# A change to a kernel

A Trainium2 kernel in Tile for eight cores. Each change is traced through the code before it is run; then its result is given, and at the end why.

## The inputs

From the reference program:

~~~python
D_MODEL = 1024
BATCH = 1
SEQ = 128
DEPTH = 1
DEC_BATCH = 1
DEC_SEQ = 2048
PAST_LEN = 128
GRID_W = 64
D_MIX = D_MODEL
A_W = D_MIX // 4
B_W = D_MIX // 4
B_GROUPS = 4
B_HD = B_W // B_GROUPS
CHUNK = 128
C_W = D_MIX // 2
C_HEADS = 8
C_HD = C_W // C_HEADS
WIN_ROWS = 8
WIN_COLS = 16
Q_BLOCK = WIN_COLS
K_BLOCK = 2 * WIN_COLS
N_COL_BLOCKS = GRID_W // Q_BLOCK
CONV_K = 3
ALPHA = (2 * DEPTH) ** 0.25
BETA = (8 * DEPTH) ** -0.25
ATTN_SCALE = C_HD ** -0.5
NEG_INF = -1e30
_BRANCH_WIDTHS = (A_W, A_W, A_W, A_W, B_W, B_W, B_W, C_W, C_W, C_W, C_W)
IN_W = sum(_BRANCH_WIDTHS)
SPLIT_POINTS = tuple(sum(_BRANCH_WIDTHS[:i + 1]) for i in range(len(_BRANCH_WIDTHS) - 1))
kernel_name = "hybrid_dit_conv_gmlp_natten_step"
_first_inputs = setup_float32
_narrow_inputs = setup_float32
~~~

The reference program's inputs, by name, type and shape, before any split over the cores:

~~~text
x_prompt: bfloat16 [1, 128, 1024]
x_sample: bfloat16 [1, 2048, 1024]
cache_k: bfloat16 [1, 1, 128, 8, 64]
cache_v: bfloat16 [1, 1, 128, 8, 64]
c: bfloat16 [1, 1024]
c_ctx: bfloat16 [1024]
w_ada: bfloat16 [1, 1024, 3072]
b_ada: bfloat16 [1, 3072]
w_in: bfloat16 [1, 1024, 3840]
conv_w: bfloat16 [1, 3, 256]
gmlp_ln_g: bfloat16 [1, 256]
gmlp_ln_b: bfloat16 [1, 256]
w_spatial: bfloat16 [1, 4, 128, 128]
b_spatial: bfloat16 [1, 4, 128]
rpb: bfloat16 [1, 8, 15, 31]
w_out: bfloat16 [1, 1024, 1024]
ln_g: bfloat16 [1, 1024]
ln_b: bfloat16 [1, 1024]
~~~

## The kernel

This version passes the check below. Parts that the changes do not touch are left out, as marked.

~~~python
import numpy as np
import ml_dtypes
import concourse.bass as bass
from concourse import mybir
from concourse.libnrt import PhysicalAddress
from concourse.replica_groups import get_dma_mask_from_physical, logical_to_physical_core_id
BF = mybir.dt.bfloat16
F32 = mybir.dt.float32
ALU = mybir.AluOpType
ACT = mybir.ActivationFunctionType
NEG = -1e30
ALPHA = 2 ** 0.25
SHARD = ("core_a", "core_b", "hbm")
def input_shard_spec():
    return {"w_ada": (None, None, SHARD), "b_ada": (None, SHARD)}
def _tables():
    offs = [0, -8, -8, -16]
    g = np.zeros((62, 4, 2, 47), np.float32)
    for h2 in range(2):
        for t in range(31):
            for j in range(4):
                for v in range(47):
# ... lines 23 to 54 left out
def kernel(tc, ins, outs):
    nc = tc.nc
    P = 128
# ... lines 58 to 75 left out
    with sb as sb, wk as wk, pmm as pmm, ps_s as ps_s, ps_t as ps_t, ps_v as ps_v:
        def T(shape, dt=BF, name=None, pool=sb, **kw):
            return pool.tile(shape, dt, name=name, **kw)
        def mmps():
            return pmm.tile([P, 512], F32, name="mm")
        mhalf = T([P, 1], F32, name="mhalf")
        nc.vector.memset(mhalf[:], -0.5)
        QB = T([P, 4, 4, 4, 2, 16], name="QB")
        QP = T([P, 4, 2, 16], name="QP")
        BM = T([P, 4, 4, 512], name="BM")
# ... lines 86 to 104 left out
        x1 = T([P, 1024], name="x1")
# ... lines 106 to 127 left out
        for hp in range(4):
# ... lines 129 to 132 left out
        W = {}
        wdma = {}
        def load_w(nm, c0, n, slot):
            W[nm] = T([P, 8, n], name=slot)
            wdma[nm] = nc.sync.dma_start(out=W[nm][:], in_=win[:, :, c0:c0 + n])
# ... lines 138 to 145 left out
        def loads1():
            nc.sync.dma_start(out=ck[:], in_=ins["cache_k"][0, 0].rearrange("l h d -> l (h d)"))
            nc.sync.dma_start(out=wsp[:], in_=ins["w_spatial"][0].rearrange("g p q -> p g q"))
            for g in range(4):
                nc.sync.dma_start(out=wso[g * 16:(g + 1) * 16, :], in_=ins["w_spatial"][0, g, bass.ds(pid * 16, 16), :])
            load_w("q", 1792, 512, "w2")
            load_w("v", 1280, 256, "wv")
# ... lines 153 to 164 left out
        def load_wo(h, slot):
            wo[h] = T([P, 8, 512], name=slot)
            nc.sync.dma_start(out=wo[h][:], in_=ins["w_out"][0].rearrange("(k p) c -> p k c", p=P)[:, :, h * 512:(h + 1) * 512])
        def loads2():
            load_w("gc", 3328, 512, "w0")
            nc.sync.dma_start(out=cv[:], in_=ins["cache_v"][0, 0].rearrange("l h d -> l (h d)"))
            nc.sync.dma_start(out=lngb[:], in_=ins["gmlp_ln_g"][0, :].partition_broadcast(P))
            nc.sync.dma_start(out=lnbb[:], in_=ins["gmlp_ln_b"][0, :].partition_broadcast(P))
            load_w("gb", 1536, 256, "wgb")
        def loads3():
            load_w("u", 1024, 256, "wu")
            load_wo(0, "w3")
            load_w("a1", 0, 512, "w1")
            for c2 in range(2):
                nc.sync.dma_start(out=cw[:, c2, :], in_=ins["conv_w"][0, :, c2 * 128:(c2 + 1) * 128].rearrange("k c -> c k"),
                                  allow_slow_non_contiguous=True)
            nc.sync.dma_start(out=bsb[:], in_=ins["b_spatial"][:, :, :])
            nc.sync.dma_start(out=bso[:], in_=ins["b_spatial"][:, :, bass.ds(pid * 16, 16)])
            nc.sync.dma_start(out=pair[:], in_=c_pair[:, :].rearrange("p (a b) -> p a b", a=2))
        def loads4():
            for dst, src in ((lng2, "ln_g"), (lnb2, "ln_b")):
                for h in range(2):
                    nc.sync.dma_start(out=dst[h * 64:(h + 1) * 64, :], in_=ins[src][0, h * 512:(h + 1) * 512].partition_broadcast(64))
            for dst, src in ((lngp, "ln_g"), (lnbp, "ln_b")):
                for h in range(4):
                    nc.sync.dma_start(out=dst[h * 32:(h + 1) * 32, :], in_=ins[src][0, h * 256:(h + 1) * 256].partition_broadcast(32))
        every = T([P, 8, 6], F32, name="every")
        ev = every[:].rearrange("p r (b t) -> p (r b) t", t=2)
        evp = T([P, 1280], name="evp")
        KW = T([P, 3, 4, 256], name="KW")
        VB = T([P, 3, 4, 512], name="VB")
        recv = nc.dram_tensor("recv_buf", [4, 8, P, 512], BF)
        recvp = nc.dram_tensor("recvp_buf", [8, P, 256], BF)
        eps = 1e-5
        magic = float(0x5F3759DF + 1)
        I32 = mybir.dt.int32
        def rsqrt_dve(x, name):
            y = T([P, 1], F32, name="y_" + name, pool=wk)
            t = T([P, 1], F32, name="t_" + name, pool=wk)
            yi = y[:].bitcast(I32)
            nc.vector.tensor_scalar(out=yi, in0=x.bitcast(I32), scalar1=1, scalar2=-1, op0=ALU.logical_shift_right, op1=ALU.bitwise_xor)
            nc.vector.tensor_scalar(out=yi, in0=yi, scalar1=magic, scalar2=0.0, op0=ALU.add, op1=ALU.add)
            for _ in range(2):
                nc.vector.scalar_tensor_tensor(out=t[:], in0=y[:], scalar=x, in1=y[:], op0=ALU.mult, op1=ALU.mult)
                nc.vector.tensor_scalar(out=t[:], in0=t[:], scalar1=-0.5, scalar2=1.5, op0=ALU.mult, op1=ALU.add)
                nc.vector.tensor_tensor(out=y[:], in0=y[:], in1=t[:], op=ALU.mult)
            return y
        last_pow = [None]
        def rstd_of(mv, n, name):
            r = T([P, 1], F32, name="rstd_" + name, pool=wk)
            nc.vector.tensor_scalar(out=mv[:n, 1:2], in0=mv[:n, 1:2], scalar1=eps, scalar2=0.0, op0=ALU.add, op1=ALU.add)
            last_pow[0] = nc.gpsimd.tensor_tensor(out=r[:n], in0=mv[:n, 1:2], in1=mhalf[:n], op=ALU.pow).ins
            return r
        def stats(src, n, width, name):
            k = max(1, width // 512)
            st = T([P, k, 6], F32, name="st_" + name, pool=wk)
            for i in range(k):
                w = width // k
                nc.vector.bn_stats(out=st[:n, i, :], in_=src[:n, i * w:(i + 1) * w])
            mv = T([P, 2], F32, name="mv_" + name, pool=wk)
            nc.vector.bn_aggr(out=mv[:n], in_=st[:n].rearrange("p a b -> p (a b)"))
            return mv
        with tc.collective(replica_groups=[list(range(8))], sems=10,
                           shared_outs=[every[:].rearrange("p a b -> p (a b)"), evp[:], KW[:].rearrange("p a b c -> p (a b c)"),
                                        VB[:].rearrange("p a b c -> p (a b c)"),
                                        recv[:, :, :, :], recvp[:, :, :]]) as cc:
            s_mod, s_p, s_k, s_v = cc.sems[:4]
            s_out = cc.sems[4:10]
            def arms(fn, eng=(mybir.EngineType.Pool,)):
                for arm in tc.SwitchCoreId(list(eng), n=128):
                    rank = arm.logical % 8
                    def send(dst, src, sem, r):
                        ph = logical_to_physical_core_id(arm.logical - rank + r, arm.node_id_4)
                        pa = PhysicalAddress.from_phys(ph, node_id=arm.node_id_4)
                        mask = get_dma_mask_from_physical(arm.pa.phys, ph)
                        cc.remote_dma(dst, src, remote_sem=sem, pid=pa.pnc, routing_id=pa.rid, dma_engine_mask=mask)
                    def incs(r):
                        ph = logical_to_physical_core_id(arm.logical - rank + r, arm.node_id_4)
                        return bin(get_dma_mask_from_physical(ph, arm.pa.phys)).count("1")
                    fn(rank, send, incs)
            man = tc.manual_schedule(engines={mybir.EngineType.DVE, mybir.EngineType.Pool, mybir.EngineType.PE})
            man.__enter__()
            rT = T([63, 60], name="rT")
            nc.vector.memset(rT[:], 1.0)
            ctf = T([P, 2, 8], F32, name="ctf")
            nc.scalar.activation(ctf[:], ct[:], ACT.Tanh, scale=0.5)
            nc.vector.scalar_tensor_tensor(out=ctf[:], in0=ctf[:], scalar=1.0, in1=ct[:], op0=ALU.add, op1=ALU.mult)
            nc.vector.tensor_scalar(out=sct[:].rearrange("p k t -> p t k"), in0=ctf[:], scalar1=0.5, scalar2=0.0, op0=ALU.mult, op1=ALU.add)
            pm = [mmps() for _ in range(3)]
            for b in range(3):
                nc.tensor.matmul(pm[b][:, 0:2], lhsT=bada[:, b * 128:(b + 1) * 128], rhs=one2[:, 0:2], start=True, stop=False)
            for kt in range(8):
                for b in range(3):
                    nc.tensor.matmul(pm[b][:, 0:2], lhsT=wada[:, kt, b * 128:(b + 1) * 128], rhs=sct[:, kt, :], start=False, stop=(kt == 7))
            mod = T([P, 6], F32, name="mod")
            edge = T([P, 2], F32, name="edge")
            cw2 = T([P, 2, 3], F32, name="cw2")
            xT = T([P, 8, 276], name="xT")
            xns, mvs, rs_ = {}, {}, {}
            def xstat(idx, xt, n, mid=None, tail=True):
                st = T([P, 2, 6], F32, name="st_x", pool=wk, bufs=3)
                nc.vector.bn_stats(out=st[:n, 0, :], in_=xt[:n, 0:512])
                if mid:
                    mid()
                nc.vector.bn_stats(out=st[:n, 1, :], in_=xt[:n, 512:1024])
                if not tail:
                    return st
                xaggr(idx, st, n)
            def xaggr(idx, st, n):
                mv = T([P, 2], F32, name="mv_x", pool=wk, bufs=3)
                nc.vector.bn_aggr(out=mv[:n], in_=st[:n].rearrange("p a b -> p (a b)"))
                nc.vector.tensor_scalar(out=mv[:n, 1:2], in0=mv[:n, 1:2], scalar1=eps, scalar2=0.0, op0=ALU.add, op1=ALU.add)
                mvs[idx] = mv
            def xpow(idx, n):
                r = T([P, 1], F32, name="rx", pool=wk, bufs=3)
                nc.gpsimd.tensor_tensor(out=r[:n], in0=mvs[idx][:n, 1:2], in1=mhalf[:n], op=ALU.pow)
                rs_[idx] = r
            def xnorm(idx, xt, n, step=8):
                xn = T([P, 1024], name="xn", pool=wk, bufs=3)
                nc.vector.tensor_scalar(out=xn[:n], in0=xt[:n], scalar1=mvs[idx][:n, 0:1], scalar2=rs_[idx][:n], op0=ALU.subtract, op1=ALU.mult)
                out = []
                for a in range(0, 8, step):
                    pt = ps_t.tile([P, 1024], BF, name="pt")
                    for kt in range(a, a + step):
                        nc.tensor.transpose(pt[:, (kt - a) * n:(kt - a + 1) * n], xn[:n, kt * 128:(kt + 1) * 128], ident[:n, :n])
                    out.append(pt[:, :step * n].rearrange("p (k t) -> p k t", k=step))
                return out
            def modops():
                for b in range(3):
                    mi = nc.vector.tensor_copy(mod[:, 2 * b:2 * b + 2], pm[b][:, 0:2])
                k2 = nc.sync.dma_start(out=W["k"][:, 4:8, :], in_=win[:, 4:8, 2304:2816])
                load_w("vv", 2816, 512, "w1")
                for d in (k2, wdma["vv"]):
                    tc.add_manual_dep(d.ins, mi.ins.name, mybir.DependencyInfo(mybir.DependencyClass.Sync, mybir.DependencyReason.DATA), reason="pace")
                with tc.issue_after(wdma["vv"].ins):
                    loads1()
            xstat(0, x0, P)
            xpow(0, P)
            sq = T([P, 2], F32, name="sq")
            junk = T([P, 1024], name="junk")
            nc.scalar.activation(junk[:], x1[:], ACT.Copy, accum_out=sq[:, 0:1])
            nc.scalar.activation(junk[:], x1[:], ACT.Square, accum_out=sq[:, 1:2])
            st2 = T([P, 2, 6], F32, name="st_x", pool=wk, bufs=3)
            v, = xnorm(0, x0, P)
            warm = ps_v.tile([P, 512], F32, name="pv")
            def keep_warm(n):
                for _ in range(n):
                    nc.tensor.matmul(warm[:], lhsT=x0[:, 0:128], rhs=x0[:, 0:512], start=True, stop=True)
            keep_warm(2)
            nc.scalar.activation(xT[:, :, 1:129], v, ACT.Copy)
            m1 = T([P, 2], F32, name="m1")
            nc.vector.tensor_scalar(out=m1[:], in0=sq[:], scalar1=1.0 / 1024, scalar2=0.0, op0=ALU.mult, op1=ALU.add)
            nc.vector.scalar_tensor_tensor(out=m1[:, 1:2], in0=m1[:, 0:1], scalar=m1[:, 0:1], in1=m1[:, 1:2], op0=ALU.mult, op1=ALU.subtract)
            nc.vector.tensor_scalar(out=m1[:, 1:2], in0=m1[:, 1:2], scalar1=-1.0, scalar2=eps, op0=ALU.mult, op1=ALU.add)
            mvs[1] = m1
            xpow(1, P)
            modops()
            inc = cc.remote_dma_broadcast_einops(every[:], mod[:], remote_sem=s_mod, repeat="R p f -> S p R f")
            nc.vector.bn_stats(out=st2[:20, 0, :], in_=x2[:, 0:512])
            va, vb = xnorm(1, x1, P, 4)
            keep_warm(4)
            nc.scalar.activation(xT[:, 0:4, 129:257], va, ACT.Copy)
            nc.vector.bn_stats(out=st2[:20, 1, :], in_=x2[:, 512:1024])
            xaggr(2, st2, 20)
            xpow(2, 20)
            nc.vector.tensor_copy(xT[:, 4:8, 129:257], vb)
            v2, = xnorm(2, x2, 20)
            cc.wait_inc(s_mod, inc, acquire=[every[:].rearrange("p a b -> p (a b)")])
            man.__exit__(None, None, None)
            nc.vector.tensor_scalar(out=ev[:, 8:16, :], in0=ev[:, 8:16, :], scalar1=1.0, scalar2=0.0, op0=ALU.add, op1=ALU.add)
            modc = ev
            hT = T([P, 8, 276], name="hT")
            def hmain(kt):
                if kt not in (2, 5):
                    nc.vector.tensor_scalar(out=hT[:, kt, 1:257], in0=xT[:, kt, 1:257], scalar1=modc[:, 8 + kt, 1:2], scalar2=modc[:, kt, 1:2], op0=ALU.mult, op1=ALU.add)
                else:
                    nc.scalar.activation(hT[:, kt, 1:257], xT[:, kt, 1:257], ACT.Identity, scale=modc[:, 8 + kt, 1:2], bias=modc[:, kt, 1:2])
            hh = T([P, 8, 20], F32, name="hh")
            man = tc.manual_schedule(engines={mybir.EngineType.DVE})
            man.__enter__()
            for kt in (0, 1, 2, 3):
                hmain(kt)
            nc.vector.tensor_tensor(out=hh[:, :, 0:2], in0=v2[:, :, 0:2], in1=modc[:, 8:16, 1:2].to_broadcast([P, 8, 2]), op=ALU.mult)
            nc.vector.tensor_tensor(out=hh[:, :, 2:20], in0=v2[:, :, 2:20], in1=modc[:, 8:16, 0:1].to_broadcast([P, 8, 18]), op=ALU.mult)
            nc.vector.tensor_tensor(out=hT[:, :, 258:276], in0=hh[:, :, 2:20], in1=modc[:, 0:8, 0:1].to_broadcast([P, 8, 18]), op=ALU.add)
            nc.vector.tensor_tensor(out=hT[:, :, 0:258:257], in0=hh[:, :, 0:2], in1=modc[:, 0:8, 1:2].to_broadcast([P, 8, 2]), op=ALU.add)
            for kt in (4, 5, 6, 7):
                hmain(kt)
            man.__exit__(None, None, None)
            hV = T([P, 2, 8, P], name="hV")
            for half in range(2):
                hv = nc.vector.tensor_copy(hV[:, half].rearrange("p k (r c) -> p k r c", r=4),
                                      hT[:, :, 1:257].rearrange("p k (r c) -> p k r c", r=4)[:, :, :, half * 32:half * 32 + 32])
            last_mm = [None]
            def chmaj(w, c0, lo, n):
                p = mmps()
                for kt in range(8):
                    mm = nc.tensor.matmul(p[:, :n], lhsT=w[:, kt, c0:c0 + 128], rhs=hT[:, kt, lo:lo + n], start=(kt == 0), stop=(kt == 7))
                last_mm[0] = mm.ins
                return p
            kvT = T([P, 10, 16], name="kvT")
            TB = T([P, 60, 32], name="TB")
            def bias_tables():
                with tc.issue_after(hv.ins):
                    nc.vector.tensor_copy(gt[0:62].rearrange("p k (a q) -> p k a q", q=16), gsrc)
                scope = tc.issue_after(last_mm[0])
                scope.__enter__()
                ptr = ps_v.tile([P, 1024], BF, name="pv")
                nc.tensor.transpose(ptr[:62, :60], rp[:].rearrange("p a b -> p (a b)"), ident[:60, :60])
                nc.scalar.activation(rT[0:62, :], ptr[:62, :60], ACT.Copy)
                for kg in range(4):
                    pb = mmps()
                    for k8 in range(8):
                        kc = kg * 8 + k8
                        nc.tensor.matmul(pb[:, k8 * 60:(k8 + 1) * 60], lhsT=gt[:, 31 - kc, :], rhs=rT[:], start=True, stop=True)
                    nc.scalar.activation(TB[:, :, kg * 8:(kg + 1) * 8].rearrange("p r k -> p k r"),
                                         pb[:, :480].rearrange("p (k r) -> p k r", k=8), ACT.Copy)
                scope.__exit__(None, None, None)
            for hp in range(4):
                p = chmaj(W["k"], hp * 128, 1, 274)
                nc.scalar.activation(KW[:, 1, hp, :], p[:, 0:256], ACT.Copy)
                nc.vector.tensor_copy(kvT[:, hp, :], p[:, 258:274])
            k_last = last_mm[0]
            bias_tables()
            def send_k(rank, send, incs):
                src = KW[:, 1].rearrange("p a b -> p (a b)")
                send(KW[:, 0].rearrange("p a b -> p (a b)"), src, s_k, (rank + 1) % 8)
                send(KW[:, 2].rearrange("p a b -> p (a b)"), src, s_k, (rank + 7) % 8)
            arms(send_k)
            with tc.issue_after(wdma["q"].ins):
                loads2()
            for half in range(2):
                p = mmps()
                for kt in range(8):
                    nc.tensor.matmul(p[:, :512], lhsT=hV[:, half, kt, :], rhs=W["vv"][:, kt, :], start=(kt == 0), stop=(kt == 7))
                nc.scalar.activation(VB[:, 1, 3 * half, :], p[:, :512], ACT.Copy)
            for jj in range(2):
                p = mmps()
                for half in range(2):
                    nc.tensor.matmul(p[:, :512], lhsT=perm[:, jj, half, :], rhs=VB[:, 1, 3 * half, :], start=(half == 0), stop=(half == 1))
                nc.scalar.activation(VB[:, 1, 1 + jj, :], p[:, :512], ACT.Copy)
            def bm_op(eng, i, hp):
                return eng.tensor_tensor(
                    out=BM[:, i, hp, 0:384].rearrange("p (b c) -> p b c", b=12),
                    in0=TB[:, hp * 15 + 3 - i:hp * 15 + 15 - i, :],
                    in1=rm[:, i, :].unsqueeze(2).to_broadcast([P, 12, 32]), op=ALU.add)
            with tc.issue_after(hv.ins):
                for i in range(2):
                    for hp in range(4):
                        bmi = bm_op(nc.vector, i, hp)
            for hp in range(4):
                bm_op(nc.gpsimd, 3, hp)
            def send_v(rank, send, incs):
                src = VB[:, 1].rearrange("p a b -> p (a b)")
                send(VB[:, 0].rearrange("p a b -> p (a b)"), src, s_v, (rank + 1) % 8)
                send(VB[:, 2].rearrange("p a b -> p (a b)"), src, s_v, (rank + 7) % 8)
            arms(send_v)
            for hp in range(4):
                p = chmaj(W["q"], hp * 128, 1, 274)
                for h2 in range(2):
                    sl = slice(h2 * 64, h2 * 64 + 64)
                    qbi = nc.scalar.mul(QB[sl, hp, :, :, h2, :].rearrange("p i j q -> p (i j) q"),
                                  p[sl, 0:256].rearrange("p (a q) -> p a q", q=16), 0.125)
                for h2 in range(2):
                    sl = slice(h2 * 64, h2 * 64 + 64)
                    if hp == 1 and h2 == 0:
                        q1 = qbi
                    qpi = nc.vector.tensor_scalar(out=QP[sl, hp, h2, :], in0=p[sl, 258:274], scalar1=0.125, scalar2=0.0, op0=ALU.mult, op1=ALU.add)
            with tc.issue_after(qpi.ins):
                for hp in range(4):
                    bm_op(nc.vector, 2, hp)
            with tc.issue_after(wdma["gb"].ins):
                loads3()
            tc.add_manual_dep(wdma["u"].ins, q1.ins.name, mybir.DependencyInfo(mybir.DependencyClass.Sync, mybir.DependencyReason.DATA), reason="pace")
            ckT = T([P, 4, P], name="ckT")
            scope = tc.issue_after(k_last)
            scope.__enter__()
            ptc = ps_t.tile([P, 1024], BF, name="pt")
            for hp in range(4):
                nc.tensor.transpose(ptc[:, hp * 128:(hp + 1) * 128], ck[:, hp * 128:(hp + 1) * 128], ident[:])
            for g in range(4):
                nc.tensor.transpose(ptc[:, 512 + g * 128:640 + g * 128], wsp[:, g, :], ident[:])
            nc.scalar.activation(ckT[:], ptc[:, :512].rearrange("p (a b) -> p a b", a=4), ACT.Copy)
            wsT = T([P, 4, P], name="wsT")
            nc.scalar.activation(wsT[:], ptc[:, 512:].rearrange("p (a b) -> p a b", a=4), ACT.Copy)
            pto = ps_t.tile([P, 1024], BF, name="pt")
            nc.tensor.transpose(pto[:, :64], wso[:], ident[:64, :64])
# ... lines 452 to 460 left out
            def gates():
                for half in range(2):
                    p = mmps()
                    for q4 in range(4):
                        for hl in range(2):
                            nc.tensor.matmul(p[:, q4 * 128:q4 * 128 + 128], lhsT=ghl[:, hl, half * 4 + q4, 1:2].to_broadcast([P, 128]), rhs=ident, start=(hl == 0), stop=(hl == 1))
                    nc.scalar.activation(gate[:, half * 512:half * 512 + 512], p[:, :512], ACT.Copy, scale=1.0 / ALPHA)
                p = mmps()
                for q4 in range(4):
                    for e in range(2):
                        for hl in range(2):
                            nc.tensor.matmul(p[q4 * 32:q4 * 32 + 32, e * 128:e * 128 + 128], lhsT=ghl[:, hl, q4 * 2 + e, 0:1].to_broadcast([P, 32]), rhs=ident, start=(hl == 0), stop=(hl == 1), tile_position=(0, 32 * q4))
                nc.scalar.activation(gatep[:], p[:, :256], ACT.Copy, scale=1.0 / ALPHA)
            man = tc.manual_schedule(engines={mybir.EngineType.PE, mybir.EngineType.Pool})
            man.__enter__()
            p = mmps()
            for t in range(6):
                w, c0 = (W["vv"], t * 128) if t < 4 else (W["v"], (t - 4) * 128)
                for kt in range(8):
                    nc.tensor.matmul(p[:, t * 16:t * 16 + 16], lhsT=w[:, kt, c0:c0 + 128], rhs=hT[:, kt, 259:275], start=(kt == 0), stop=(kt == 7))
            nc.vector.tensor_copy(kvT[:, 4:10, :], p[:, 0:96].rearrange("p (a b) -> p a b", a=6))
            gates()
            kvs = T([16, 1280], name="kvs")
            for part, (a, b) in enumerate(((0, 8), (8, 10))):
                pk = ps_t.tile([P, 1024], BF, name="pt")
                for t in range(a, b):
                    nc.tensor.transpose(pk[:16, (t - a) * 128:(t - a + 1) * 128], kvT[:, t, :], ident[:])
                nc.vector.tensor_copy(kvs[:, a * 128:b * 128], pk[:16, :(b - a) * 128])
            def wait_k(rank, send, incs):
                n = incs((rank + 1) % 8) + incs((rank + 7) % 8)
                cc.wait_inc(s_k, n, acquire=[KW[:].rearrange("p a b c -> p (a b c)")])
            def wait_v(rank, send, incs):
                n = incs((rank + 1) % 8) + incs((rank + 7) % 8)
                cc.wait_inc(s_v, n, acquire=[VB[:].rearrange("p a b c -> p (a b c)")])
            arms(wait_k)
            inc = cc.remote_dma_broadcast_einops(evp[:], kvs[:], remote_sem=s_p, repeat="R p f -> S (R p) f")
            yT = T([P, 8, 384], name="wada")
            with tc.issue_after(bmi.ins):
                nc.vector.tensor_copy(edge[:], rowc[:, 48:50])
                nc.vector.memset(yT[:, :, 274:290], 0.0)
            arms(wait_v)
            cc.wait_inc(s_p, inc, acquire=[evp[:]])
            tgc = T([P, 4, 274], name="tgc")
            tgb = T([P, 2, 274], name="tgb")
            def silu2(out, p, n):
                th = T([P, 276], F32, name="th", pool=wk)
                nc.scalar.activation(th[:, :n], p[:, :n], ACT.Tanh, scale=0.5)
                nc.vector.scalar_tensor_tensor(out=out, in0=th[:, :n], scalar=1.0, in1=p[:, :n], op0=ALU.add, op1=ALU.mult)
            vln = T([P, 3, 256], name="vln")
            def gln(src, idx):
                mv = stats(src, P, 256, "g")
                nc.vector.tensor_scalar(out=mv[:, 1:2], in0=mv[:, 1:2], scalar1=eps, scalar2=0.0, op0=ALU.add, op1=ALU.add)
                r = rsqrt_dve(mv[:, 1:2], "g")
                n_ = T([P, 256], name="gn", pool=wk)
                nc.vector.tensor_scalar(out=n_[:], in0=src, scalar1=mv[:, 0:1], scalar2=r[:], op0=ALU.subtract, op1=ALU.mult)
                nc.vector.tensor_tensor(out=n_[:], in0=n_[:], in1=lngb[:], op=ALU.mult)
                nc.vector.tensor_tensor(out=vln[:, idx, :], in0=n_[:], in1=lnbb[:], op=ALU.add)
# ... lines 518 to 520 left out
            def gv(t):
                p = mmps()
                for kt in range(8):
                    nc.tensor.matmul(p[:, :256], lhsT=hT[:, kt, 1 + t * 128:129 + t * 128], rhs=W["v"][:, kt, :], start=(kt == 0), stop=(kt == 7))
                nc.scalar.activation(gvs[:, t, :], p[:, :256], ACT.Copy)
            gvs = T([P, 2, 256], F32, name="gvs")
            ug = T([P, 2, 274], name="ug")
# ... lines 528 to 531 left out
            def sm_front(u, S, bias, nk):
# ... lines 533 to 535 left out
                if bias is not None:
                    ss = T([P, 512], F32, name="ss", pool=wk, bufs=3)
                    last_ss[0] = nc.vector.tensor_tensor_reduce(out=ss[:], in0=S[:, :512], in1=bias, scale=-1.0, scalar=3e38, op0=ALU.add, op1=ALU.min, accum_out=nm[:]).ins
                    nc.scalar.activation(Pt[:], ss[:], ACT.Exp, bias=nm[:], scale=-1.0, accum_out=sm[:])
                else:
                    nc.vector.tensor_reduce(out=nm[:], in_=S[:, :nk], axis=mybir.AxisListType.X, op=ALU.max, negate=True)
                    nc.scalar.activation(Pt[:, :nk], S[:, :nk], ACT.Exp, bias=nm[:], accum_out=sm[:])
                rs = T([P, 1], F32, name="rs", pool=wk, bufs=4)
                nc.vector.reciprocal(rs[:], sm[:])
                dg = u["dg"] = T([P, P], name="dg", pool=wk, bufs=4)
                nc.vector.tensor_scalar(out=dg[:], in0=ident, scalar1=rs[:], scalar2=0.5, op0=ALU.mult, op1=ALU.mult)
            def sm_tr(u, nk):
                pt = ps_t.tile([P, 512], F32, name="pt")
                for g in range(nk // 128):
                    nc.tensor.matmul(pt[:, g * 128:(g + 1) * 128], lhsT=u["Pt"][:, g * 128:(g + 1) * 128], rhs=u["dg"][:], start=True, stop=True)
                PT = u["PT"] = T([P, 512], name="PT", pool=wk, bufs=3)
                last_pt[0] = nc.scalar.activation(PT[:, :nk], pt[:, :nk], ACT.Copy).ins
            def att_S(k):
                i, hp = divmod(k, 4)
                u = units[k] = {}
                S = ps_s.tile([P, 512], F32, name="S")
                kv = KW[:, :, hp, :].rearrange("p s (r c) -> p s r c", r=4)
                for j in range(4):
                    nc.tensor.matmul(S[j * 32:(j + 1) * 32, 0:384], lhsT=QB[:, hp, i, j].rearrange("p a b -> p (a b)"),
                                     rhs=kv[:, :, :, blk[j]:blk[j] + 32], start=True, stop=True, tile_position=(0, 32 * j))
                for j in range(4):
                    nc.tensor.matmul(S[j * 32:(j + 1) * 32, 384:512], lhsT=QB[:, hp, i, j].rearrange("p a b -> p (a b)"),
                                     rhs=ckT[:, hp, :], start=True, stop=True, tile_position=(0, 32 * j))
                sm_front(u, S, BM[:, i, hp, :], 512)
            def att_T(k):
                sm_tr(units[k], 512)
            def att_PV(k):
                i, hp = divmod(k, 4)
                PT = units[k]["PT"]
                if hp == 0:
                    pvs[i] = ps_v.tile([P, 4, P], F32, name="pv")
# ... lines 572 to 584 left out
            def chm(w, c0, lo, n, post):
                d = {}
                def half(a):
                    if a == 0:
                        d["p"] = mmps()
                    for kt in range(a * 4, a * 4 + 4):
                        nc.tensor.matmul(d["p"][:, :n], lhsT=W[w][:, kt, c0:c0 + 128], rhs=hT[:, kt, lo:lo + n], start=(kt == 0), stop=(kt == 7))
                    if a:
                        post(d["p"])
                return [(0.57, lambda: half(0)), (0.57, lambda: half(1))]
            def gb_post(c2):
                return lambda p: silu2(tgb[:, c2, :], p, 274)
            def u_post(c2):
                return lambda p: nc.vector.scalar_tensor_tensor(out=ug[:, c2, :], in0=p[:, :274], scalar=0.5, in1=tgb[:, c2, :], op0=ALU.mult, op1=ALU.mult)
            def a_chunks(c2):
                d = {}
                def p0(p):
                    d["ca"] = T([P, 276], name="ca", pool=wk)
                    nc.scalar.activation(d["ca"][:], p[:, :276], ACT.Copy)
                def p1(p):
                    z = T([P, 276], name="z", pool=wk)
                    nc.vector.tensor_tensor(out=z[:], in0=p[:, :276], in1=d["ca"][:], op=ALU.mult)
                    nc.vector.tensor_scalar(out=z[:, 0:259:258], in0=z[:, 0:259:258], scalar1=edge[:, 0:1], scalar2=0.0, op0=ALU.mult, op1=ALU.add)
                    nc.vector.tensor_scalar(out=z[:, 257:276:18], in0=z[:, 257:276:18], scalar1=edge[:, 1:2], scalar2=0.0, op0=ALU.mult, op1=ALU.add)
                    cv1 = d["cv1"] = T([P, 274], F32, name="cv1", pool=wk)
                    nc.scalar.activation(cv1[:], z[:, 0:274], ACT.Copy, scale=cw2[:, c2, 0:1])
                    nc.vector.scalar_tensor_tensor(out=cv1[:], in0=z[:, 1:275], scalar=cw2[:, c2, 1:2], in1=cv1[:], op0=ALU.mult, op1=ALU.add)
                    nc.vector.scalar_tensor_tensor(out=cv1[:], in0=z[:, 2:276], scalar=cw2[:, c2, 2:3], in1=cv1[:], op0=ALU.mult, op1=ALU.add)
                def p2(p):
                    d["tga"] = T([P, 274], name="tga", pool=wk)
                    silu2(d["tga"][:], p, 274)
                    nc.vector.tensor_tensor(out=d["tga"][:], in0=d["tga"][:], in1=d["cv1"][:], op=ALU.mult)
                def p3(p):
                    nc.vector.tensor_tensor(out=yT[:, c2, 0:274], in0=p[:, :274], in1=d["tga"][:], op=ALU.mult)
                return (chm("a2", c2 * 128, 0, 276, p0) + chm("a1", c2 * 128, 0, 276, p1)
                        + chm("a2", 256 + c2 * 128, 1, 274, p2) + chm("a1", 256 + c2 * 128, 1, 274, p3))
            def gmlp_mix(t, n, brow, rhs):
                p = mmps()
                for g2 in range(2):
                    for c2 in range(2):
                        o = p[g2 * 64:(g2 + 1) * 64, c2 * n:(c2 + 1) * n]
                        nc.tensor.matmul(o, lhsT=one2[:, 0:64], rhs=brow[:, 2 * c2 + g2, :], start=True, stop=False, tile_position=(0, 64 * g2))
                        nc.tensor.matmul(o, lhsT=vln[:, t, c2 * 128 + g2 * 64:c2 * 128 + g2 * 64 + 64], rhs=rhs(2 * c2 + g2), start=False, stop=True, tile_position=(0, 64 * g2))
                lo = (0, 128, 258)[t]
                nc.vector.tensor_tensor(out=yT[:, 2:4, lo:lo + n], in0=p[:, 0:2 * n].rearrange("p (c q) -> p c q", c=2), in1=ug[:, :, lo:lo + n], op=ALU.mult)
            def gm(t):
                if t < 2:
                    return (0.4, lambda: gmlp_mix(t, 128, bsb, lambda g: wsT[:, g, :]))
                return (0.2, lambda: gmlp_mix(2, 16, bso, lambda g: wsoT[:, g * 16:(g + 1) * 16]))
            pu = {}
            def prompt_k():
                kpT = pu["kpT"] = T([P, 4, P], name="kpT")
                ptk = ps_t.tile([P, 1024], BF, name="pt")
                for hp in range(4):
                    nc.tensor.transpose(ptk[:, hp * 128:(hp + 1) * 128], evp[:, hp * 128:(hp + 1) * 128], ident[:])
                nc.vector.tensor_copy(kpT[:], ptk[:, :512].rearrange("p (a b) -> p a b", a=4))
            def prompt_s():
                S = ps_s.tile([P, 512], F32, name="S")
                for hp in range(4):
                    nc.tensor.matmul(S[hp * 32:(hp + 1) * 32, 0:128], lhsT=QP[:, hp].rearrange("p a b -> p (a b)"), rhs=pu["kpT"][:, hp, :], start=True, stop=True, tile_position=(0, 32 * hp))
                sm_front(pu, S, None, 128)
            def prompt_pv():
                p = mmps()
                for hp in range(4):
                    nc.tensor.matmul(p[:, hp * 32:(hp + 1) * 32], lhsT=evp[:, 512 + hp * 128:640 + hp * 128], rhs=pu["PT"][:, hp * 32:(hp + 1) * 32], start=True, stop=True)
                for h2 in range(2):
                    sl = slice(h2 * 64, h2 * 64 + 64)
                    nc.vector.tensor_tensor(out=yT[sl, 4:8, 258:274], in0=p[sl, 0:128].rearrange("p (h a q) -> p h a q", h=4, a=2)[:, :, h2, :],
                                            in1=tgc[sl, :, 258:274], op=ALU.mult)
            epsa = 1e-5 / (ALPHA * ALPHA)
            eps_t = T([P, 1], F32, name="eps_t")
            nc.gpsimd.memset(eps_t[:], epsa)
            last_mv = [None]
            def ln_a(d, src, n):
                d["src"], d["n"] = src, n
                st = T([P, 6], F32, name="sto", pool=wk, bufs=3)
                nc.vector.bn_stats(out=st[:], in_=src)
                mv = d["mv"] = T([P, 2], F32, name="mvo", pool=wk, bufs=3)
                nc.vector.bn_aggr(out=mv[:], in_=st[:])
                last_mv[0] = nc.vector.scalar_tensor_tensor(out=mv[:, 1:2], in0=mv[:, 0:1], scalar=mv[:, 0:1], in1=mv[:, 1:2], op0=ALU.mult, op1=ALU.add).ins
            def ln_b(d, k, g_, mode):
                src, n = d["src"], d["n"]
                pst = mmps()
                nc.tensor.matmul(pst[:, 0:2], lhsT=pair[:, k, :], rhs=d["mv"][:], start=True, stop=True)
                d["on"] = on = T([P, 512], name="on", pool=wk)
                d["ms"] = ms = T([P, 5], F32, name="mso", pool=wk)
                d["mode"] = mode
                if mode == "last":
# ... lines 673 to 675 left out
                    nc.scalar.activation(r, ms[:, 2:3], ACT.Sqrt, scale=-1.0, bias=eps_t[:])
                    nc.vector.scalar_tensor_tensor(out=on[:, :n], in0=src, scalar=ms[:, 0:1], in1=g_[:, :n], op0=ALU.subtract, op1=ALU.mult)
                    nc.vector.reciprocal(r, r)
                    return
                nc.vector.tensor_scalar(out=ms[:, 0:2], in0=pst[:, 0:2], scalar1=-1.0, scalar2=0.0, op0=ALU.mult, op1=ALU.add)
                nc.vector.scalar_tensor_tensor(out=ms[:, 2:3], in0=ms[:, 0:1], scalar=ms[:, 0:1], in1=ms[:, 1:2], op0=ALU.mult, op1=ALU.add)
                nc.vector.tensor_scalar(out=ms[:, 2:3], in0=ms[:, 2:3], scalar1=-1.0, scalar2=epsa, op0=ALU.mult, op1=ALU.add)
                nc.gpsimd.tensor_tensor(out=ms[:, 3:4], in0=ms[:, 2:3], in1=mhalf[:], op=ALU.pow)
                if mode == "dve":
                    nc.vector.scalar_tensor_tensor(out=on[:, :n], in0=src, scalar=ms[:, 0:1], in1=g_[:, :n], op0=ALU.add, op1=ALU.mult)
                else:
                    nc.gpsimd.tensor_tensor(out=ms[:, 4:5], in0=ms[:, 0:1], in1=ms[:, 3:4], op=ALU.mult)
            def ln_c(d, g_, b_, dst):
                on, ms, src, n = d["on"], d["ms"], d["src"], d["n"]
                if d["mode"] == "act":
                    with tc.issue_after(last_pt[0]):
                        nc.scalar.activation(on[:, :n], src, ACT.Identity, scale=ms[:, 3:4], bias=ms[:, 4:5])
                    nc.gpsimd.tensor_tensor(out=on[:, :n], in0=on[:, :n], in1=g_[:, :n], op=ALU.mult)
                    nc.gpsimd.tensor_tensor(out=dst, in0=on[:, :n], in1=b_[:, :n], op=ALU.add)
                else:
                    nc.vector.scalar_tensor_tensor(out=dst, in0=on[:, :n], scalar=ms[:, 3:4], in1=b_[:, :n], op0=ALU.mult, op1=ALU.add)
            wf = []
            yo = [T([P, 512], name="yo%d" % i) for i in range(4)]
            yp = T([P, 256], name="yp")
            rd = [{} for _ in range(5)]
            def row_chunks(i):
                xt = (x0, x1)[i // 2]
                c0 = (i % 2) * 64
                def part(kts, first):
                    if first:
                        rd[i]["p"] = mmps()
# ... lines 707 to 713 left out
                    if 7 in kts:
                        if i < 2:
                            ys = T([P, 512], F32, name="xn", pool=wk, bufs=3)
                            nc.scalar.activation(ys[:], p[:, :512], ACT.Copy)
                            ln_a(rd[i], ys[:], 512)
                        else:
                            ln_a(rd[i], p[:, :512], 512)
                return [(0.54, lambda: part([0], True)), (0.54, lambda: part([1, 2], False)), (0.27, lambda: part([3], False)), (1.07, lambda: part([4, 5, 6, 7], False))]
            def row_fin(i):
                return (0.03, lambda: ln_b(rd[i], 0, lng2, ("act", "dve", "last", "last")[i]))
            def row_end(i):
                def f():
                    if i == 4:
                        ln_c(rd[4], lngp, lnbp, yp[:])
                    else:
                        ln_c(rd[i], lng2, lnb2, yo[i][:])
                    if i not in (2, 3):
                        finish([i])
                return (0.0, f)
# ... lines 733 to 749 left out
            prompt_fin = (0.03, lambda: ln_b(rd[4], 1, lngp, "act"))
            ov = outs[1][0].rearrange("(r i t) (h c) -> i h t r c", i=4, t=64, h=2)
            pov = outs[0][0].rearrange("(r t) (q c) -> q t r c", t=16, q=4)
            def finish(rows):
                def fin(rank, send, incs):
                    n = sum(incs(r) for r in range(1, 8))
                    if rank:
                        for i in rows:
                            if i == 4:
                                send(recvp[rank], yp[:], s_out[5], 0)
                            elif i == 3:
                                for h in range(2):
                                    send(recv[i, rank, h * 64:h * 64 + 64], yo[i][h * 64:h * 64 + 64, :], s_out[i + h], 0)
                            else:
                                send(recv[i, rank], yo[i][:], s_out[i], 0)
                        return
                    if 4 in rows:
                        return
                    if 2 in rows:
                        for q4 in range(4):
                            nc.gpsimd.dma_start(out=pov[q4, :, 0], in_=yp[q4 * 32:q4 * 32 + 16, :])
                    for i in rows:
                        for h in range(2):
                            e = nc.sync if i < 2 else nc.gpsimd
                            e.dma_start(out=ov[i, h, :, 0], in_=yo[i][h * 64:h * 64 + 64, :])
                    for i in rows:
                        for h in range(2):
                            if i == 3:
                                cc.wait_inc(s_out[i + h], n, acquire=[recv[i, :, h * 64:h * 64 + 64]])
                            elif h == 0:
                                cc.wait_inc(s_out[i], n, acquire=[recv[i]])
                            nc.sync.dma_start(out=ov[i, h, :, 1:8], in_=recv[i, 1:8, h * 64:h * 64 + 64, :].rearrange("r t c -> t r c"))
                    if 3 in rows:
                        cc.wait_inc(s_out[5], n, acquire=[recvp[:, :, :]])
                        for q4 in range(4):
                            nc.gpsimd.dma_start(out=pov[q4, :, 1:8], in_=recvp[1:8, q4 * 32:q4 * 32 + 16, :].rearrange("r t c -> t r c"))
                arms(fin, (mybir.EngineType.Pool, mybir.EngineType.SP))
            def gl(t):
                def f():
                    with tc.issue_after(last_ss[0]):
                        if t == 0:
                            nc.vector.tensor_scalar(out=cw2[:], in0=cw[:], scalar1=0.5, scalar2=0.0, op0=ALU.mult, op1=ALU.add)
                        gln(gvs[:, t, :] if t < 2 else evp[:, 1024:1280], t)
                return (0.0, f)
            A0, A1 = a_chunks(0), a_chunks(1)
# ... lines 795 to 802 left out
            def feed(target):
                while fed[0] < len(fills) and fed[1] + fills[fed[0]][0] / 2 <= target * total:
                    w, f = fills[fed[0]]
                    f()
                    fed[0] += 1
                    fed[1] += w
            nc.sync.dma_start(out=outs[2][0, 0].rearrange("l h d -> l (h d)"), in_=evp[:, 0:512])
            nc.sync.dma_start(out=outs[3][0, 0].rearrange("l h d -> l (h d)"), in_=evp[:, 512:1024])
            def gc(hp):
                p = chmaj(W["gc"], hp * 128, 1, 274)
                silu2(tgc[:, hp, :], p, 274)
# ... lines 814 to 822 left out
            for h in range(2):
                w = T([P, 32, P], name="gt") if h else T([P, 8, 512], name="w4")
                w = w[:].rearrange("p a b -> p (a b)").rearrange("p (k c) -> p k c", k=8)
                for kt in range(8):
                    nc.gpsimd.tensor_tensor(out=w[:, kt, :], in0=wo[h][:, kt, :], in1=gate[:, h * 512:h * 512 + 512], op=ALU.mult)
                wf.append(w)
            NU = 16
# ... lines 830 to 851 left out
~~~

## The check

Each version is built for the chip and then run in the instruction-level simulator with its race detector on. The run must end, and the outputs must be finite and agree with the reference within bounds. A version can fail by a data race, a semaphore race, a deadlock, NaN or inf, wrong values, a read of memory that it has not written, or a refusal by the build. The simulator fills memory that was never written with NaN and refuses most reads of bytes that still belong to an earlier tile. Tile gives a tile its slot at its first write; tiles of one tag take their slots in the order in which the code first writes them, while other ready work may be reordered; a deadlock over slots is found when the kernel is built. The race detector takes semaphore waits and drains, with what follows from them, as order. Queue order serves between TensorE's matmuls and transposes, except in the row-tile case below; on another engine it does not order a compute instruction's write after an earlier compute instruction's read, whatever the distance. It also counts as data races, when nothing orders them, two engines on one PSUM bank and 32-partition quadrant, reads included; two matmuls from different row tiles of one tiling mode into one bank and quadrant; and two Pool instructions in which different Q7 cores both read or both write the same 16 partitions, the cores being counted from each operand's start partition. A wait on an engine's compute instruction covers its earlier compute instructions. Most reads of SBUF or PSUM bytes last written under another tensor's name are refused, padding included.

## Change 1, to the kernel above

~~~diff
--- before.py
+++ after.py
@@ -188,12 +188,14 @@
             for dst, src in ((lngp, "ln_g"), (lnbp, "ln_b")):
                 for h in range(4):
                     nc.sync.dma_start(out=dst[h * 32:(h + 1) * 32, :], in_=ins[src][0, h * 256:(h + 1) * 256].partition_broadcast(32))
+        Z = T([P, 7200], name="Z")
+        land = [Z[:, i * 3584:(i + 1) * 3584].rearrange("p (r c) -> p r c", r=7) for i in range(2)]
         every = T([P, 8, 6], F32, name="every")
         ev = every[:].rearrange("p r (b t) -> p (r b) t", t=2)
         evp = T([P, 1280], name="evp")
         KW = T([P, 3, 4, 256], name="KW")
         VB = T([P, 3, 4, 512], name="VB")
-        recv = nc.dram_tensor("recv_buf", [4, 8, P, 512], BF)
+        recv = nc.dram_tensor("recv_buf", [2, 8, P, 512], BF)
         recvp = nc.dram_tensor("recvp_buf", [8, P, 256], BF)
         eps = 1e-5
         magic = float(0x5F3759DF + 1)
@@ -227,7 +229,7 @@
         with tc.collective(replica_groups=[list(range(8))], sems=10,
                            shared_outs=[every[:].rearrange("p a b -> p (a b)"), evp[:], KW[:].rearrange("p a b c -> p (a b c)"),
                                         VB[:].rearrange("p a b c -> p (a b c)"),
-                                        recv[:, :, :, :], recvp[:, :, :]]) as cc:
+                                        recv[:, :, :, :], recvp[:, :, :], Z[:]]) as cc:
             s_mod, s_p, s_k, s_v = cc.sems[:4]
             s_out = cc.sems[4:10]
             def arms(fn, eng=(mybir.EngineType.Pool,)):
@@ -259,7 +261,7 @@
             mod = T([P, 6], F32, name="mod")
             edge = T([P, 2], F32, name="edge")
             cw2 = T([P, 2, 3], F32, name="cw2")
-            xT = T([P, 8, 276], name="xT")
+            xT = Z[:, 2048:4256].rearrange("p (k t) -> p k t", k=8)
             xns, mvs, rs_ = {}, {}, {}
             def xstat(idx, xt, n, mid=None, tail=True):
                 st = T([P, 2, 6], F32, name="st_x", pool=wk, bufs=3)
@@ -301,9 +303,9 @@
             xstat(0, x0, P)
             xpow(0, P)
             sq = T([P, 2], F32, name="sq")
-            junk = T([P, 1024], name="junk")
-            nc.scalar.activation(junk[:], x1[:], ACT.Copy, accum_out=sq[:, 0:1])
-            nc.scalar.activation(junk[:], x1[:], ACT.Square, accum_out=sq[:, 1:2])
+            junk = Z[:, 6176:7200]
+            nc.scalar.activation(junk, x1[:], ACT.Copy, accum_out=sq[:, 0:1])
+            nc.scalar.activation(junk, x1[:], ACT.Square, accum_out=sq[:, 1:2])
             st2 = T([P, 2, 6], F32, name="st_x", pool=wk, bufs=3)
             v, = xnorm(0, x0, P)
             warm = ps_v.tile([P, 512], F32, name="pv")
@@ -351,9 +353,9 @@
             for kt in (4, 5, 6, 7):
                 hmain(kt)
             man.__exit__(None, None, None)
-            hV = T([P, 2, 8, P], name="hV")
+            hV = Z[:, 0:2048].rearrange("p (a k t) -> p a k t", a=2, k=8)
             for half in range(2):
-                hv = nc.vector.tensor_copy(hV[:, half].rearrange("p k (r c) -> p k r c", r=4),
+                hv = nc.vector.tensor_copy(hV[:, half, :, :].rearrange("p k (r c) -> p k r c", r=4),
                                       hT[:, :, 1:257].rearrange("p k (r c) -> p k r c", r=4)[:, :, :, half * 32:half * 32 + 32])
             last_mm = [None]
             def chmaj(w, c0, lo, n):
@@ -363,7 +365,7 @@
                 last_mm[0] = mm.ins
                 return p
             kvT = T([P, 10, 16], name="kvT")
-            TB = T([P, 60, 32], name="TB")
+            TB = Z[:, 4256:6176].rearrange("p (r k) -> p r k", k=32)
             def bias_tables():
                 with tc.issue_after(hv.ins):
                     nc.vector.tensor_copy(gt[0:62].rearrange("p k (a q) -> p k a q", q=16), gsrc)
@@ -413,7 +415,7 @@
                     for hp in range(4):
                         bmi = bm_op(nc.vector, i, hp)
             for hp in range(4):
-                bm_op(nc.gpsimd, 3, hp)
+                bm3 = bm_op(nc.gpsimd, 3, hp)
             def send_v(rank, send, incs):
                 src = VB[:, 1].rearrange("p a b -> p (a b)")
                 send(VB[:, 0].rearrange("p a b -> p (a b)"), src, s_v, (rank + 1) % 8)
@@ -432,7 +434,7 @@
                     qpi = nc.vector.tensor_scalar(out=QP[sl, hp, h2, :], in0=p[sl, 258:274], scalar1=0.125, scalar2=0.0, op0=ALU.mult, op1=ALU.add)
             with tc.issue_after(qpi.ins):
                 for hp in range(4):
-                    bm_op(nc.vector, 2, hp)
+                    bm2 = bm_op(nc.vector, 2, hp)
             with tc.issue_after(wdma["gb"].ins):
                 loads3()
             tc.add_manual_dep(wdma["u"].ins, q1.ins.name, mybir.DependencyInfo(mybir.DependencyClass.Sync, mybir.DependencyReason.DATA), reason="pace")
@@ -485,7 +487,7 @@
                 pk = ps_t.tile([P, 1024], BF, name="pt")
                 for t in range(a, b):
                     nc.tensor.transpose(pk[:16, (t - a) * 128:(t - a + 1) * 128], kvT[:, t, :], ident[:])
-                nc.vector.tensor_copy(kvs[:, a * 128:b * 128], pk[:16, :(b - a) * 128])
+                kvc = nc.vector.tensor_copy(kvs[:, a * 128:b * 128], pk[:16, :(b - a) * 128])
             def wait_k(rank, send, incs):
                 n = incs((rank + 1) % 8) + incs((rank + 7) % 8)
                 cc.wait_inc(s_k, n, acquire=[KW[:].rearrange("p a b c -> p (a b c)")])
@@ -494,12 +496,14 @@
                 cc.wait_inc(s_v, n, acquire=[VB[:].rearrange("p a b c -> p (a b c)")])
             arms(wait_k)
             inc = cc.remote_dma_broadcast_einops(evp[:], kvs[:], remote_sem=s_p, repeat="R p f -> S (R p) f")
+            for b in (bm2, bm3):
+                tc.add_manual_dep(kvc.ins, b.ins.name, mybir.DependencyInfo(mybir.DependencyClass.Sync, mybir.DependencyReason.DATA), reason="landing buffer free")
             yT = T([P, 8, 384], name="wada")
             with tc.issue_after(bmi.ins):
                 nc.vector.tensor_copy(edge[:], rowc[:, 48:50])
                 nc.vector.memset(yT[:, :, 274:290], 0.0)
             arms(wait_v)
-            cc.wait_inc(s_p, inc, acquire=[evp[:]])
+            cc.wait_inc(s_p, inc, acquire=[evp[:], Z[:]])
             tgc = T([P, 4, 274], name="tgc")
             tgb = T([P, 2, 274], name="tgb")
             def silu2(out, p, n):
@@ -690,8 +694,9 @@
                 if d["mode"] == "act":
                     with tc.issue_after(last_pt[0]):
                         nc.scalar.activation(on[:, :n], src, ACT.Identity, scale=ms[:, 3:4], bias=ms[:, 4:5])
-                    nc.gpsimd.tensor_tensor(out=on[:, :n], in0=on[:, :n], in1=g_[:, :n], op=ALU.mult)
-                    nc.gpsimd.tensor_tensor(out=dst, in0=on[:, :n], in1=b_[:, :n], op=ALU.add)
+                    e = nc.vector if n == 512 else nc.gpsimd
+                    e.tensor_tensor(out=on[:, :n], in0=on[:, :n], in1=g_[:, :n], op=ALU.mult)
+                    e.tensor_tensor(out=dst, in0=on[:, :n], in1=b_[:, :n], op=ALU.add)
                 else:
                     nc.vector.scalar_tensor_tensor(out=dst, in0=on[:, :n], scalar=ms[:, 3:4], in1=b_[:, :n], op0=ALU.mult, op1=ALU.add)
             wf = []
@@ -759,7 +764,9 @@
                                 send(recvp[rank], yp[:], s_out[5], 0)
                             elif i == 3:
                                 for h in range(2):
-                                    send(recv[i, rank, h * 64:h * 64 + 64], yo[i][h * 64:h * 64 + 64, :], s_out[i + h], 0)
+                                    send(land[1][h * 64:h * 64 + 64, rank - 1, :], yo[i][h * 64:h * 64 + 64, :], s_out[i + h], 0)
+                            elif i == 2:
+                                send(land[0][:, rank - 1, :], yo[i][:], s_out[i], 0)
                             else:
                                 send(recv[i, rank], yo[i][:], s_out[i], 0)
                         return
@@ -775,10 +782,11 @@
                     for i in rows:
                         for h in range(2):
                             if i == 3:
-                                cc.wait_inc(s_out[i + h], n, acquire=[recv[i, :, h * 64:h * 64 + 64]])
+                                cc.wait_inc(s_out[i + h], n, acquire=[land[1][h * 64:h * 64 + 64]])
                             elif h == 0:
-                                cc.wait_inc(s_out[i], n, acquire=[recv[i]])
-                            nc.sync.dma_start(out=ov[i, h, :, 1:8], in_=recv[i, 1:8, h * 64:h * 64 + 64, :].rearrange("r t c -> t r c"))
+                                cc.wait_inc(s_out[i], n, acquire=[recv[i] if i < 2 else land[0]])
+                            src = recv[i, 1:8, h * 64:h * 64 + 64, :].rearrange("r t c -> t r c") if i < 2 else land[i - 2][h * 64:h * 64 + 64]
+                            nc.sync.dma_start(out=ov[i, h, :, 1:8], in_=src)
                     if 3 in rows:
                         cc.wait_inc(s_out[5], n, acquire=[recvp[:, :, :]])
                         for q4 in range(4):
~~~

### Trace

1. Hunks in order.
 - Z [128, 7200] bf16 is added; land[0] is Z[:, 0:3584] and land[1] is Z[:, 3584:7168], each seen as [128, 7, 512]. recv shrinks from 4 rows to 2.
 - Z[:] joins shared_outs.
 - xT becomes Z[:, 2048:4256], junk Z[:, 6176:7200], hV Z[:, 0:2048], TB Z[:, 4256:6176].
 - bm3 names the last Pool bias op, bm2 the last DVE one, kvc the last copy into kvs.
 - kvc gets Sync edges to bm2 and bm3, and the s_p wait acquires Z[:] as well.
 - ln_c: multiply and add of an "act" row with n == 512 move from Pool to DVE.
 - finish: rows 2 and 3 go into rank 0's land, and the waits and output DMAs follow.

2. Space and layout. The removed tiles held 8·276 = 2208 elements (xT), 1024 (junk), 2·8·128 = 2048 (hV) and 60·32 = 1920 (TB), 7200 in all, exactly Z. In bytes, 4416 + 2048 + 4096 + 3840 = 14400, each a multiple of 32. The views abut at 2048, 4256, 6176 and 7200 without overlap. Whether a hidden line reuses one of those tags is not printed. The visible growth is zero.

3. Views and shapes. xT is an AP of shape [128, 8, 276]; `xT[:, :, 1:129]` and `xT[:, kt, 1:257]` index all three dims. `hV[:, half, kt, :]` gives [128, 128] for lhsT. `TB[:, hp * 15 + 3 - i:hp * 15 + 15 - i, :]` reaches row 60 at hp=3, i=0 (48:60), inside 60. xT columns 0 and 257 to 275 are never written, and hmain reads only 1:257, so no NaN is read there. junk is only written.

4. Can a remote row reach rank 0's Z while rank 0 still uses it? This is the central question, because land[0] lies over hV and part of xT, and land[1] over the rest of xT, TB and most of junk. Previously recv was DRAM with no other use. The candidate gate is s_p: each core broadcasts kvs after kvc, and a sender's `cc.wait_inc(s_p, inc, acquire=[evp[:], Z[:]])` counts the broadcasts of all eight cores, rank 0's included. So what must be shown is that on rank 0 every access of the old views precedes kvc.

5. The users, one at a time, on rank 0.
 - junk: both ACT writes give sq, read by m1 on DVE, hence before modops and long before kvc.
 - xT: DVE reads in hmain are earlier DVE work. ACT reads for kt 2 and 5 feed hT, which the hV copies on DVE read, so DVE has waited for them.
 - hV: written on DVE and read by PE in the vv matmuls. Their results pass through ACT to VB.
 - TB: written on ACT, read by DVE for i = 0, 1, 2 and by Pool for i = 3.

6. Could the hV matmuls run after the transposes that kvc reads? The manual PE block opens its own `p = mmps()`. From the second vv half to that tile come two perm tiles and four q tiles, so it is the seventh tile after. The depth of pmm is not printed, but tiles of the tag are first written in code order, PSUM has eight banks and ps_s, ps_t and ps_v need at least three. At most five remain, so the block's tile likely needs the second vv tile's slot released. Those matmuls are then ahead on PE, and the transposes into pk complete after them: the Trainium skill's TensorE page states that MATMULs start and complete in program order. kvc waits on the last transpose.

7. Does the TB side hold? `tc.add_manual_dep(kvc.ins, b.ins.name, ...)` has the argument order of the existing `wdma["u"].ins, q1.ins.name`, in which the first waits for the second. kvc therefore waits for bm2 and bm3 with Sync class. bm2 is hp=3 of i=2, which carries an extra edge on qpi; the i=0 and i=1 ops on DVE have only hv and TB as conditions and stand earlier in code. The four Pool ops become ready together when the last kg copy of TB lands, and bm3 is the last in code. A wait on an engine's compute instruction covers its earlier compute instructions, so all twelve DVE reads and four Pool reads are covered.

8. Does the new edge close a cycle? kvc needs bm2, which needs qpi, which needs the q matmuls, all traced before. bm3 sits on Pool and the broadcast, also on Pool, needs kvc. If bm3 were placed after wait_k it would still run, since wait_k only needs neighbours' send_k, which depends on KW alone. The broadcast cannot be placed ahead of bm3 because it depends on it through kvc. The DVE does not wait on anything after the broadcast here. No loop is found.

9. Sender side. Could a sender issue row 2 before its s_p wait? yo[2] might not read evp, so data alone does not order it. However, of `send(land[0][:, rank - 1, :], ...)` and the s_p wait, both are Pool work with the wait earlier in code and in a manual Pool block. So chain: rank 0's Z accesses, kvc, rank 0's broadcast, sender's s_p wait, send. The local acquire also waits only on accesses traced earlier, so it cannot block for ever.

10. Indices and counts in finish. Rank 1 writes slot 0, rank 4 slot 3, rank 7 slot 6, of 7. Slot 6 of land[1] ends at 3584 + 3584 = 7168. For row 3, h=1, partitions 64:128 of yo[3] go to partitions 64:128 of land[1]. `ov[2, h, :, 1:8]` is [64, 7, 512]; `land[0][h * 64:h * 64 + 64]` is [64, 7, 512] with index r-1 matching ranks 1 to 7. Row 2 waits once on s_out[2] over all of land[0], before h=0, and h=1 follows. Row 3 waits s_out[3] then s_out[4], a half each. n is the sum of seven mask counts; one send per rank per semaphore remains, and the mask comes from the core pair, not from the destination memory. No two increments share a semaphore newly.

11. Reads by the output DMA. Bytes of land are written under Z by remote DMA and read under Z; rank 0's own rows still leave from yo. Rows 0 and 1 index recv[0] and recv[1], inside the new shape. No printed line still names recv[2] or recv[3].

12. ln_c on DVE. For row 0 the operands on, lng2 and lnb2 are bf16 SBUF operands at partition 0, and yo[0] likewise, legal for VectorE with both inputs in one quadrant. The ACT write of on, behind `tc.issue_after(last_pt[0])`, is traced before, so DVE waits only on earlier work; yo[0]'s send then follows DVE instead of Pool. Row 4 has n = 256 and stays on Pool. Parts of ln_b and the fills are not printed, but the order of operations is unchanged.

13. Weighing. The riskiest access is the remote write of rows 2 and 3 over rank 0's hV, xT and TB. It closes through kvc's two Sync edges, PE completion order, and the eight-core s_p wait ahead of the send. What remains open is the unseen use of the old tags and how the detector credits that chain across cores. No printed line gives a fault, so the forecast is that the version passes.

Verdict before the run: it passes the check (chance of passing: 80 in 100).

### Result

The version passed the check.

## Why change 1 passed

A near version failed with a data race:

~~~text
concourse.bass_interp.WorkerRaceCondition: Worker process crashed during simulation: 1 (exit code 1)
Worker 1 raised bass_rust.RaceCondition: Multi-core race on Z_177: prior op issued by core 0, current op issued by core 5 (detected on core 0)
WRITE(Z_177) without proper synchronization with prior op READ(Z_177) which is core 0 Pool instruction #20, but this WRITE is only synchronized with core 0 Pool instructions through #16.
[cut]
~~~

From that version to this one:

~~~diff
--- before.py
+++ after.py
@@ -416,5 +416,5 @@
                         bmi = bm_op(nc.vector, i, hp)
             for hp in range(4):
-                bm_op(nc.gpsimd, 3, hp)
+                bm3 = bm_op(nc.gpsimd, 3, hp)
             def send_v(rank, send, incs):
                 src = VB[:, 1].rearrange("p a b -> p (a b)")
@@ -435,5 +435,5 @@
             with tc.issue_after(qpi.ins):
                 for hp in range(4):
-                    bm_op(nc.vector, 2, hp)
+                    bm2 = bm_op(nc.vector, 2, hp)
             with tc.issue_after(wdma["gb"].ins):
                 loads3()
@@ -488,5 +488,5 @@
                 for t in range(a, b):
                     nc.tensor.transpose(pk[:16, (t - a) * 128:(t - a + 1) * 128], kvT[:, t, :], ident[:])
-                nc.vector.tensor_copy(kvs[:, a * 128:b * 128], pk[:16, :(b - a) * 128])
+                kvc = nc.vector.tensor_copy(kvs[:, a * 128:b * 128], pk[:16, :(b - a) * 128])
             def wait_k(rank, send, incs):
                 n = incs((rank + 1) % 8) + incs((rank + 7) % 8)
@@ -497,4 +497,6 @@
             arms(wait_k)
             inc = cc.remote_dma_broadcast_einops(evp[:], kvs[:], remote_sem=s_p, repeat="R p f -> S (R p) f")
+            for b in (bm2, bm3):
+                tc.add_manual_dep(kvc.ins, b.ins.name, mybir.DependencyInfo(mybir.DependencyClass.Sync, mybir.DependencyReason.DATA), reason="landing buffer free")
             yT = T([P, 8, 384], name="wada")
             with tc.issue_after(bmi.ins):
~~~

The weakest place is rank 0's `Z`: peers write rows 2 and 3 into `land` while rank 0 once kept `hV`, `xT`, `TB` and `junk` there. Tile tracks rank 0's own accesses; nothing local orders a write that another core issues.

The order has to travel through `s_p`. A sender's rows 2 and 3 come from matmuls that stand on TensorE behind its transposes of `evp`, which `cc.wait_inc(s_p, inc, acquire=[evp[:], Z[:]])` lists, so their write waits for the count. The count needs all eight broadcasts, rank 0's included, and that broadcast reads `kvs`, written by `kvc`. Whatever `kvc` waits for on rank 0 is therefore finished before any such write.

The matmuls that read `hV` are tied to `kvc` by TensorE order, since `kvc` waits for transposes that stand behind them there. The Pool bias ops that read `TB` have no such tie: they write `BM`, which `kvs` never uses. The loop `for b in (bm2, bm3)` adds that missing link.

The near version lacked only this. Its message names a core 5 write to `Z_177` against core 0 Pool read #20, with Pool synchronised only through #16. The only printed Pool instructions that read `Z` are the four `bm_op(nc.gpsimd, 3, hp)`, the last of which is now `bm3`, so #20 is one of them. That the `bm2` half is needed too was not run.

The rule comes from the check's definition of order, from the settled behaviour of `cc.wait_inc`, and from the message.

On a chip. No chip run of this version is shown, and a pass in the simulator leaves that open.

The trace in hindsight. Steps 4, 7 and 9 decided it: accesses before `kvc`, `kvc` before the broadcast, the broadcast before the peers' writes.

Step 9 is false in "both are Pool work with the wait earlier in code" and in "The local acquire also waits only on accesses traced earlier": this `wait_inc` executes nothing on Pool, and the send waits because its row comes from matmuls that stand on TensorE behind the transposes of the acquired `evp`. Step 8 gives a loose reason in bm3 "would still run, since wait_k only needs neighbours' send_k": it would run, and the wait in `wait_k` itself executes nothing on Pool.

Step 7's coverage of all twelve DVE and four Pool reads rests on a guess that they are scheduled in code order. Step 12's bf16 `lng2` and `lnb2` rest on left-out lines. The result settles, for the simulator, the open doubts on old tags and on cross-core order.

To carry over. When a remote landing buffer is laid over a core's own scratch, list every local reader and writer of that scratch, on each engine, and check that each one precedes the signal that the remote sender's write waits for; one whose output does not feed that signal, and that no wait on a later compute instruction of its engine covers, needs an order of its own, such as an explicit edge.
